# A change to a kernel

A Trainium2 kernel in raw Bass. Each change is traced through the code before it is run; then its result is given, and at the end why.

## The inputs

From the reference program:

~~~python
D_MODEL = 1024
BATCH = 1
SEQ = 1024
DEPTH = 1
DEC_BATCH = 1
DEC_SEQ = 1024
PAST_LEN = 128
HEAD_DIM = 64
HEADS_PER_GROUP = 4
ATTN_PATTERNS = ((128, 1), (512, 4), (2048, 16))
N_ATTN_HEADS = HEADS_PER_GROUP * len(ATTN_PATTERNS)
ATTN_WIDTH = N_ATTN_HEADS * HEAD_DIM
ATTN_OUT_WIDTH = HEADS_PER_GROUP * HEAD_DIM
ROPE_DIM = HEAD_DIM // 4
ROPE_THETA = 500000.0
POOL_WINDOWS = (2, 4, 8, 16)
POOL_WIDTH = D_MODEL // 2
POOL_GROUP = POOL_WIDTH // len(POOL_WINDOWS)
IN_WIDTH = POOL_WIDTH + 3 * ATTN_WIDTH
D_FF = -(-8 * D_MODEL // (3 * 256)) * 256
BLOCK_Q = 64
NORM_EPS = 1e-6
kernel_name = "gated_pool_dilated_attn_encoder"
_drawn_inputs = setup_inputs
def setup_inputs(seed: int = 0) -> dict:
    key = jax.random.key(seed)
    ks = jax.random.split(key, 18)
    f32 = jnp.float32
    def dense(k, shape, fan_in):
        return jax.random.normal(k, shape, f32) * (fan_in ** -0.5)
    def gain(k, shape):
        return 1.0 + 0.05 * jax.random.normal(k, shape, f32)
    return {
        "x_prompt": jax.random.normal(ks[0], (BATCH, SEQ, D_MODEL), f32),
        "x_sample": jax.random.normal(ks[1], (DEC_BATCH, DEC_SEQ, D_MODEL), f32),
        "norm_mix": gain(ks[2], (DEPTH, D_MODEL)),
        "w_in": dense(ks[3], (DEPTH, D_MODEL, IN_WIDTH), D_MODEL),
        "pool_maps": dense(ks[4], (DEPTH, len(POOL_WINDOWS), POOL_GROUP, POOL_GROUP), POOL_GROUP),
        "pool_scale": gain(ks[5], (DEPTH, POOL_WIDTH)),
        "w_up_pool": dense(ks[6], (DEPTH, POOL_WIDTH, D_MODEL), POOL_WIDTH),
        "w_up_attn": dense(ks[7], (DEPTH, ATTN_OUT_WIDTH, D_MODEL), ATTN_OUT_WIDTH),
        "w_gate": dense(ks[8], (DEPTH, D_MODEL, 2 * D_MODEL), D_MODEL),
        "b_gate": 0.02 * jax.random.normal(ks[9], (DEPTH, 2 * D_MODEL), f32),
        "w_out": dense(ks[10], (DEPTH, D_MODEL, D_MODEL), D_MODEL),
        "norm_ffn": gain(ks[11], (DEPTH, D_MODEL)),
        "w_ffn_gate": dense(ks[12], (DEPTH, D_MODEL, D_FF), D_MODEL),
        "w_ffn_up": dense(ks[13], (DEPTH, D_MODEL, D_FF), D_MODEL),
        "w_ffn_down": dense(ks[14], (DEPTH, D_FF, D_MODEL), D_FF),
        "norm_final": gain(ks[15], (D_MODEL,)),
    }
def setup_inputs(seed=0):
    import zlib
    import numpy as np
    out = dict(_drawn_inputs(seed))
    spreads = {}
    factors = {'b_gate': 8.0}
    for name, (base, spread) in spreads.items():
        noise = np.random.default_rng([zlib.crc32(name.encode()), seed]).standard_normal(out[name].shape)
        drawn = base * np.exp(spread * noise) if base else spread * noise
        out[name] = __import__('jax').numpy.asarray(drawn.astype(out[name].dtype))
    for name, factor in factors.items():
        out[name] = (out[name] * factor).astype(out[name].dtype)
    return out
~~~

## The kernel

This version passes the check below. Parts that the changes do not touch are left out, as marked.

~~~python
from contextlib import ExitStack
import numpy as np
import concourse.bass as bass
from concourse import mybir
F32 = mybir.dt.float32
F32R = mybir.dt.float32r
ALU = mybir.AluOpType
ACT = mybir.ActivationFunctionType
AX_X = mybir.AxisListType.X
P = 128
SEQS, T, D = 2, 1024, 1024
KD = D // P
TT = T // P
H2 = 512
HEAD, HPG, GROUPS = 64, 4, 3
# ... lines 16 to 21 left out
FF_TILES = FF // P
# ... lines 23 to 25 left out
UNITS = 2 * TT
# ... lines 27 to 34 left out
N_QK, N_VP = 6, GROUPS
# ... lines 36 to 39 left out
N_PAIRS = FF0 + FF_PAIRS
FRONT = 7 * FF0
N_PROD = 7 * N_PAIRS
KC = FF_TILES // 2
DOWN = (("A11", 0, True, ((0, 0),)), ("S1", 1, True, ((1, 1),)), ("S2", 0, False, ((0, 1),)),
# ... lines 45 to 52 left out
FINAL = (0, 2, 4, 6, 1, 3, 5, 7)
# ... lines 54 to 81 left out
N2_AFTER = {8 + v: [v - 1] for v in range(1, 8)}
N2_AFTER.update({17: [7, 8], 18: [9, 10], 19: [11, 12], 20: [13, 14]})
# ... lines 84 to 91 stand in the diff
    "s_full": N_UNITS, "s_read": N_UNITS, "negmax_ready": N_UNITS, "p_ready": N_UNITS, "pt_full": N_UNITS,
    "pt_ready": N_UNITS, "o_full": N_UNITS, "o_ready": N_UNITS,
# ... lines 94 to 97 left out
    "y_sum": TT, "yhi_ready": TT, "y_ready": TT, "wo_hi_ready": N_WO, "wo_ready": N_WO, "wo_used": 21,
    "out_full": OUT_ADDS, "x_added": OUT_ADDS + 32,
# ... lines 100 to 106 stand in the diff
                 "va_in0": 6, "va_in1": 6, "gst_stored0": 2 * N_SPILL, "gst_stored1": 2 * N_SPILL,
                 "rec_in0": 4, "rec_in1": 4, "wu_in0": 8, "wu_in1": 8, "gl_in0": 4, "gl_in1": 4,
                 "wo_in0": N_WO // 2, "wo_in1": N_WO // 2, "ff_stored0": 36, "ff_stored1": 30,
                 "a12_stored0": 6, "a12_stored1": 5})
DMA_SEMS.update({f"v_stored{g}": 4 for g in range(GROUPS)})
# ... lines 112 to 117 left out
def due(name, s, n):
    step = 16 if name in DMA_SEMS else 1
    return (s * PER_SEQ[name] + n) * step
# ... lines 121 to 135 left out
def chunks(g, b):
    lo, wid, tiles, _ = window(g, b)
    at = [v_tokens(g)[v] for v in tiles]
    assert min(at)[0] == lo and sum(n for _, n in at) == wid
    return [(first - lo, n) for first, n in at]
class Chain:
    def __init__(self, eng, sem):
        self.eng, self.sem, self.n = eng, sem, 0
    def link(self, ins):
        self.n += 1
        ins.then_inc(self.sem, 1)
        self.eng.wait_ge(self.sem, self.n)
def encoder(nc, x, w_in, maps, w_up_pool, w_up_attn, w_gate, w_out, w_fg, w_fu, w_fd,
# ... lines 149 to 151 left out
    with ctx:
        def sem(name):
            return ctx.enter_context(nc.semaphore(name))
        base = 16512
        def at(name, offset, shape, dt=F32):
            return nc.alloc_sbuf_tensor_at(name, [P] + shape, dt, offset=base + offset)
        SP_ = 28672
        S = at("S", 0, [4, 7, 2, 4, P], F32R)
        XR = 4 * SP_
        WR = XR + 32768
        WX = WR + 36864
        SR = WX + 20480
# ... lines 164 to 174 stand in the diff
        t_lo = [at(f"t_lo{r}", WR + 18432 + 4096 * r, [H2], F32R) for r in range(RING)]
# ... lines 176 to 183 stand in the diff
        V = [at(f"V_att{r}", XR + 16384 + 4608 * r, [9, P]) for r in range(2)]
        prob, probT = at("prob", XR + 25600, [2, 2, 256]), at("probT", XR + 29696, [4, P])
        gst = [at(f"gst{r}", WX + 2048 * r, [H2]) for r in range(2)]
        Uh, pw0, pw1 = (at(name, WX + 4096 + 2112 * n, [H2 + 16]) for n, name in enumerate(("Uh", "pw0", "pw1")))
        pool_hi, pool_lo = at("pool_hi", WX + 6208, [H2], F32R), at("pool_lo", WX + 8320, [H2], F32R)
# ... lines 189 to 206 left out
        wo_hi = [at(f"wo_hi{r}", o, [D], F32R) for r, o in enumerate(wo_at)]
        wo_lo = [at(f"wo_lo{r}", o + 4096, [D], F32R) for r, o in enumerate(wo_at)]
        xn2 = [at(f"xn2_{p}", WR + 16384 * (1 - p % 2), [2, D]) for p in range(4)]
        mixed2 = [[at(f"mixed2_{p}_{c}", o + 2048 * c, [4, P]) for c in range(4)]
                  for p, o in enumerate((S3_ + 4096, S2_, S3_ + 4096, WR + 8192))]
# ... lines 212 to 218 stand in the diff
        d_at = (WR + 8192, WR + 12288, WX + 8192, WX + 12288)
# ... lines 220 to 225 stand in the diff
            o = off[0]
            off[0] = o + (n + 31) // 32 * 32
# ... lines 228 to 235 stand in the diff
        ps = ctx.enter_context(nc.psum_tensor("ps", [P, 8, H2], F32))
# ... lines 237 to 249 stand in the diff
            [sems[f"{name}{r}"] for r in range(2)] for name in (
                "wraw_in", "qk_stored", "qa_in", "va_in", "gst_stored", "rec_in", "wu_in", "gl_in", "wo_in",
# ... lines 252 to 265 left out
        def half(h):
            return slice(h * H2, (h + 1) * H2)
        x_t = x.rearrange("s (t p) d -> s t p d", p=P)
        out_t = out.rearrange("s (t p) d -> s t p d", p=P)
        block = ctx.enter_context(nc.Block())
        @block.sync
        def _(sp):
# ... lines 273 to 278 left out
            def pair_columns(n):
# ... lines 280 to 291 left out
                return (w, P * i), (w, P * (i + KC))
            def load_pair(s, n):
                for j, (w, c) in enumerate(pair_columns(n)):
                    sp.dma_start(wraw_of(n)[:, :, j, :], w[:, :, c:c + P]).then_inc(wraw_in[n % 2], 16)
# ... lines 296 to 321 stand in the diff
                sp.dma_start(v_rows[g, half(h), P * j:P * j + P].rearrange("(b p) c -> p b c", p=P), vst[c][:, :, :]
                             ).then_inc(v_stored[g], 16)
            def store_spill(s, n, c):
# ... lines 325 to 328 left out
                    sp.wait_ge(sums_done, due("sums_done", s, 5 * n + 2 + c))
# ... lines 330 to 336 stand in the diff
            def load_v(s, p):
                g, c = p // 2, slice(P * (p % 2), P * (p % 2 + 1))
                dst, src = V[p % 2], v_rows[g][:, c]
                if p < 2:
                    sp.wait_ge(v_stored[0], due("v_stored0", s, 4))
                    sp.wait_ge(qk_ready, due("qk_ready", s, 24))
# ... lines 343 to 345 left out
                if g == 0:
                    sp.dma_start(dst[:, 0:7, :], src[RADIUS:T - RADIUS, :].rearrange("(j p) c -> p j c", p=P)
                                 ).then_inc(va_in[p % 2], 16)
                    sp.dma_start(dst[0:RADIUS, 7, :], src[0:RADIUS, :]).then_inc(va_in[p % 2], 16)
                    sp.dma_start(dst[0:RADIUS, 8, :], src[T - RADIUS:T, :]).then_inc(va_in[p % 2], 16)
# ... lines 351 to 362 left out
            def load_channels(s, e):
# ... lines 364 to 371 left out
                dst, src = (Uh[:, 8:8 + H2 + 8], slice(0, H2 + 8)) if h == 0 else (Uh[:, 0:8 + H2], slice(H2 - 8, T))
# ... lines 373 to 423 left out
            def load_rows(s, m):
# ... lines 425 to 429 left out
                sp.wait_ge(t_ready, due("t_ready", s, max(m - 3, N_PROD - 7)))
                if o == 0 and k == 0:
                    sp.wait_ge(prod_done, due("prod_done", s, N_PROD - 6))
                if o == 0 and k == 2:
                    sp.wait_ge(t_ready, due("t_ready", s, N_PROD - 1))
# ... lines 435 to 438 left out
                if o == 5:
                    sp.wait_ge(t_made, due("t_made", s, PAIR_SUMS + 2 * KC + k + 1))
                sp.dma_start(R[r][k][:, :], w_fd_r[c * KC + k][:, half(j)]).then_inc(r_in[q % 4], 16)
            def load_part(s, m):
                o, k = divmod(m - N_PROD, KC)
                r = (m - N_PROD) % 4
                if m >= N_PROD + 4:
# ... lines 446 to 452 stand in the diff
                        sp.wait_ge(t_ready, due("t_ready", s, 7 * n))
                        load_pair(s, n + 1)
# ... lines 455 to 470 left out
                    if m == 7 * SPILL0 + 2:
                        sp.wait_ge(vt_full, due("vt_full", s, 12))
                        sp.dma_start(maps_raw[:, :, :], maps.rearrange("g c d -> c g d")).then_inc(maps_in, 16)
# ... lines 474 to 513 left out
                for op in range(4, N_WO):
                    if op < 8:
                        for t in (2 * op - 8, 2 * op - 7):
                            sp.dma_start(X[:, t, :], x_t[s, t]).then_inc(xr_in, 16)
# ... lines 518 to 523 left out
                for i in range(steps - 1):
                    for n in (FF0 + 2 * i + 2, FF0 + 2 * i + 3):
                        sp.wait_ge(t_ready, due("t_ready", s, 7 * (n - 1)))
# ... lines 527 to 531 left out
                for m in range(N_PROD, N_OPS):
                    load_rows(s, m)
                    load_part(s, m)
                    if m == N_PROD + 3:
# ... lines 536 to 541 stand in the diff
                return ([a[:, c * H2:(c + 1) * H2].rearrange("p (k c) -> p k c", c=P) for a in xs for c in range(2)])
            def mix_first(s, w, p):
                s1, s2 = (mixed1, mixed2)[w][p][0][:, :, :], (mixed1, mixed2)[w][p][1][:, :, :]
                a11, a12, a21, a22 = parts_of([xb[p][0], xb[p][1]] if w == 0 else [xn2[p][:, 0, :], xn2[p][:, 1, :]])
                n = 16 * w + 4 * p
                pool.wait_ge(xn_ready, due("xn_ready", s, 8 * w + 2 * p + 2))
                if w == 0 and p == 2:
                    pool.wait_ge(tr_full, due("tr_full", s, 7))
                if w == 1 and p == 2:
                    pool.wait_ge(tr_full, due("tr_full", s, 35))
                nc.gpsimd.tensor_tensor(s1, a21, a22, ALU.add).then_inc(mix_made, 1)
                pool.wait_ge(mix_made, due("mix_made", s, n + 1))
                nc.gpsimd.tensor_tensor(s2, s1, a11, ALU.subtract).then_inc(mix_made, 1)
            def mix_last(s, w, p):
                s2, s3, s4 = ((mixed1, mixed2)[w][p][c][:, :, :] for c in range(1, 4))
                a11, a12, a21, a22 = parts_of([xb[p][0], xb[p][1]] if w == 0 else [xn2[p][:, 0, :], xn2[p][:, 1, :]])
                n = 16 * w + 4 * p
                nc.gpsimd.tensor_tensor(s3, a11, a21, ALU.subtract).then_inc(mix_made, 1)
                pool.wait_ge(mix_made, due("mix_made", s, n + 2))
                nc.gpsimd.tensor_tensor(s4, a12, s2, ALU.subtract).then_inc(mix_made, 1)
            def low_part(s, m, src):
                pool.wait_ge(thi_ready, due("thi_ready", s, m + 1))
                r = m % RING
                shape = (lambda a: a.rearrange("p (k c) -> p k c", c=P)) if len(src.shape) == 3 else (lambda a: a)
                nc.gpsimd.tensor_tensor(shape(t_lo[r][:, :]), src, shape(t_hi[r][:, :]).bitcast(F32), ALU.subtract
                                        ).then_inc(t_ready, 1)
# ... lines 568 to 611 left out
            def rows_sum(s, o, k):
# ... lines 613 to 616 left out
                if o == 1:
                    loaded(1)
                    pool.wait_ge(t_ready, due("t_ready", s, N_PROD + k + 1))
                    a, b, c = r1, r2, r1
                elif o == 2:
                    loaded(2)
                    pool.wait_ge(t_ready, due("t_ready", s, N_PROD + KC + k + 1))
                    a, b, c = r1, r3, r1
                elif o == 4:
                    pool.wait_ge(t_made, due("t_made", s, PAIR_SUMS + k + 1))
                    a, b, c = r2, r3, r2
                else:
                    pool.wait_ge(t_ready, due("t_ready", s, N_PROD + 2 * KC + k + 1))
                    a, b, c = r1, r3, r1
                nc.gpsimd.tensor_tensor(a, b, c, ALU.subtract).then_inc(t_made, 1)
# ... lines 632 to 638 left out
            def out_low(s, op):
                pool.wait_ge(wo_hi_ready, due("wo_hi_ready", s, op + 1))
                if op == 0:
                    pool.wait_ge(wu_ready, due("wu_ready", s, TT))
                r = SLOT_OF[op]
# ... lines 644 to 650 stand in the diff
                    mix_last(s, 0, p)
                for n in range(FF0):
# ... lines 653 to 677 left out
                for m in range(N_PROD, N_OPS):
                    o, k = divmod(m - N_PROD, KC)
                    o_next, k_next = divmod(m + 1 - N_PROD, KC)
                    if o_next in (1, 2, 4):
                        rows_sum(s, o_next, k_next)
# ... lines 683 to 688 stand in the diff
                    if m == N_PROD + 2:
                        third_sum(s, i)
                    if m == N_PROD + 3:
                        fourth_sum(s, i)
        @block.tensor
        def _(pe):
# ... lines 695 to 704 left out
            def part_transposes(s, w, fs):
                made = {"S1": 1, "S2": 2, "S3": 3, "S4": 4}
                for f in fs:
                    p, q = divmod(f, 7)
                    part = TR_ORDER[q]
                    b = TR_BANK[28 * w + f]
                    low, high = ((xb[p][0], xb[p][1]) if w == 0 else (xn2[p][:, 0, :], xn2[p][:, 1, :]))
                    m = (mixed1, mixed2)[w][p]
                    src = {"A11": low[:, 0:H2], "A12": low[:, H2:D], "A22": high[:, H2:D]}
                    pe.wait_ge(xn_ready, due("xn_ready", s, 8 * w + 2 * p + 2))
                    if part in made:
                        pe.wait_ge(mix_made, due("mix_made", s, 16 * w + 4 * p + made[part]))
                    bank_read(b)
                    for k in range(4):
                        tile = m[made[part] - 1][:, k, :] if part in made else src[part][:, k * P:(k + 1) * P]
                        ins = nc.tensor.transpose(ps[:, b, k * P:(k + 1) * P], tile, ident_sb[:, :])
                    ins.then_inc(tr_full, 1)
                    last[b] = ("s_ready", s, 28 * w + f + 1)
            def scores(s, unit):
                g, p, b = unit // UNITS, unit // TT, unit % TT
                lo, wid, _, _ = window(g, b)
# ... lines 726 to 864 left out
            def down_products(s, m):
                o, k = divmod(m - N_PROD, KC)
                part, group, begins, _ = DOWN[o]
                pe.wait_ge(t_ready, due("t_ready", s, m + 1))
                pe.wait_ge(d_ready, due("d_ready", s, m - N_PROD + 1))
                slot, d = m % RING, (m - N_PROD) % 4
                for t in range(4):
# ... lines 872 to 875 left out
                    ins = three(ps[:, b, :], y, (t_hi[slot][:, :], t_lo[slot][:, :]), begins and k == 0, k == KC - 1)
                    if t == 3:
                        ins.then_inc(prod_done, 1)
                    elif k == KC - 1:
                        ins.then_inc(down_full, 1)
# ... lines 881 to 887 stand in the diff
                        if m in VT_AFTER:
# ... lines 889 to 900 left out
                for t in OUT_ROUNDS[-1][0]:
                    for visit in range(len(VISITS) - 3, len(VISITS)):
                        out_products(s, visit, (t,))
                        part_transposes(s, 1, N2_LAST[t, visit])
                part_transposes(s, 1, range(N2_DONE, 28))
                for n in range(FF0, N_PAIRS):
                    for m in range(7 * n, 7 * n + 7):
                        pair_product(s, m)
# ... lines 909 to 914 stand in the diff
                             (edge_sb[:, :, :], edge)):
                act.dma_start(dst, src).then_inc(const_in, 16)
# ... lines 917 to 919 left out
            def stats(s, n, t, x_now, squares):
                nc.scalar.activation(squares[:, :], x_now, ACT.Square, accum_out=ss[:, t:t + 1]).then_inc(ss_ready, 1)
                act.wait_ge(ss_ready, due("ss_ready", s, n))
                nc.scalar.activation(std[:, t:t + 1], ss[:, t:t + 1], ACT.Sqrt,
                                     bias=eps[:, :], scale=1.0 / D).then_inc(std_ready, 1)
# ... lines 925 to 938 stand in the diff
            def operand_hi(s, m):
                r = m % RING
                if s or m >= RING:
                    act.wait_ge(prod_done, due("prod_done", s, max(m - RING + 1, 0)))
                dst = t_hi[r][:, :]
                if m >= N_PROD:
# ... lines 945 to 949 left out
                    else:
                        act.wait_ge(t_made, due("t_made", s, PAIR_SUMS + KC * (0, 0, 1, 1, 2, 0, 3)[o] + k + 1))
                else:
# ... lines 953 to 956 left out
                    if made:
                        act.wait_ge(t_made, due("t_made", s, 4 * n + made))
                    src = (w[:, 0:4, 0, :], t2[:, :, :], w[:, 4:8, 0, :], w[:, 0:4, 1, :], t1[:, :, :],
                           w[:, 4:8, 0, :], w[:, 4:8, 1, :])[o]
                    dst = blocks(dst)
                    if n == FF0 and o < RING:
                        act.wait_ge(tr_full, due("tr_full", s, 28 + N2_DONE))
                nc.scalar.copy(dst, src).then_inc(thi_ready, 1)
# ... lines 965 to 973 left out
            def first_result(s, n):
                act.wait_ge(prod_done, due("prod_done", s, 7 * n + 3))
                if n < SPILL0:
# ... lines 977 to 979 left out
                    dst = vT[0][:, :]
                else:
                    dst = gst[0][:, :]
# ... lines 983 to 992 left out
            def exp_unit(s, unit):
                wid = window(unit // UNITS, unit % TT)[1]
                act.wait_ge(negmax_ready, due("negmax_ready", s, unit + 1))
                for h in range(2):
                    ins = nc.scalar.activation(prob[:, unit % 2, h, 0:wid], masked[:, h, 0:wid], ACT.Exp,
                                               bias=o_st[:, unit % 4, 2 * HEAD + h:2 * HEAD + h + 1],
                                               scale=HEAD ** -0.5,
                                               accum_out=o_st[:, unit % 4, 2 * HEAD + 2 + h:2 * HEAD + 3 + h])
# ... lines 1001 to 1047 left out
            def sigmoid(s, j, a):
                r = j % 2
                act.wait_ge(gl_in[r], due(f"gl_in{r}", s, j // 2 + 1))
                nc.scalar.activation(gl[r][:, a, :], gl[r][:, a, :], ACT.Sigmoid,
                                     bias=b_g[:, 8 * a + j:8 * a + j + 1]).then_inc(sig_ready, 1)
# ... lines 1053 to 1073 left out
            def silu(s, n, c):
                h, j = RESULTS[c]
                i = (n - FF0) // 2
                if c == 0:
                    act.wait_ge(prod_done, due("prod_done", s, 7 * n + 3))
# ... lines 1079 to 1083 left out
                nc.scalar.activation(act_f[i % 2][:, j, h, :], ps[:, bank0(n) + c, :], ACT.Silu).then_inc(silu_done, 1)
# ... lines 1085 to 1092 left out
            def part_hi(s, m):
                d = m - N_PROD
                act.wait_ge(d_in[d % 4], due(f"d_in{d % 4}", s, d // 4 + 1))
                if d in (2, 3):
                    act.wait_ge(t_ready, due("t_ready", s, N_PROD))
                elif d > 3:
                    act.wait_ge(prod_done, due("prod_done", s, m - 3))
# ... lines 1100 to 1117 stand in the diff
                operand_hi(s, 2)
                for m in range(FRONT):
                    n, o = divmod(m, 7)
# ... lines 1121 to 1138 left out
                    if m == 7 * SPILL0 + 3:
                        round_maps(s)
# ... lines 1141 to 1146 stand in the diff
                        merge_scale(s, (m - MERGE0) // 6, [(m - MERGE0) % 2])
                    if m == MERGE0 + 4:
# ... lines 1149 to 1158 left out
                for j in range(TT):
# ... lines 1160 to 1168 left out
                    if j == 4:
                        act.dma_start(gain2[:, :], norm_ffn.partition_broadcast(P)).then_inc(gffn_in, 16)
# ... lines 1171 to 1199 left out
                for m in range(N_PROD, N_OPS):
                    o, k = divmod(m - N_PROD, KC)
                    if m + 4 < N_OPS:
                        part_hi(s, m + 4)
                        operand_hi(s, m + 4)
# ... lines 1205 to 1219 stand in the diff
            chain = Chain(dve, dve_chain)
            V_ = nc.vector
            def blocks(a):
                return a.rearrange("p (k c) -> p k c", c=P)
            def normed(s, n, t, out, src, gain, ready):
                dve.wait_ge(std_ready, due("std_ready", s, n))
# ... lines 1226 to 1235 stand in the diff
                if t == 4:
# ... lines 1237 to 1243 stand in the diff
                    n, part = 28 * w + f, PARTS.index(TR_ORDER[q])
                    dve.wait_ge(shi_ready, due("shi_ready", s, n + 1))
                    V_.tensor_tensor(S[:, p, part, 1, :, :], blocks(ps[:, TR_BANK[n], :]),
                                     S[:, p, part, 0, :, :].bitcast(F32), ALU.subtract).then_inc(s_ready, 1)
# ... lines 1248 to 1262 left out
            def after_product(s, m):
# ... lines 1264 to 1270 left out
                dve.wait_ge(prod_done, due("prod_done", s, m + 1))
# ... lines 1272 to 1284 left out
            def rope_job(s, n, c):
# ... lines 1286 to 1289 left out
                else:
                    dve.wait_ge(prod_done, due("prod_done", s, 7 * n + 3))
                if job:
                    dve.wait_ge(qk_ready, due("qk_ready", s, job))
# ... lines 1294 to 1308 stand in the diff
                _, wid, _, m = window(unit // UNITS, unit % TT)
                dve.wait_ge(s_full, due("s_full", s, unit + 1))
                if unit == 0:
                    dve.wait_ge(v_stored[GROUPS - 1], due(f"v_stored{GROUPS - 1}", s, 4))
                    dve.wait_ge(mask_in, due("mask_in", s, 2))
# ... lines 1314 to 1324 left out
            def window_sums(s, e):
                g, h = POOL_JOBS[e]
                dve.wait_ge(uh_in, due("uh_in", s, e + 1))
# ... lines 1328 to 1348 left out
            def merge_differences(s, batch):
# ... lines 1350 to 1354 left out
                for g in range(GROUPS):
                    ins = V_.tensor_tensor(heads(d3[:, g, :]), heads(mn[:, :]), neg[g], ALU.subtract)
                ins.then_inc(diff_ready, 1)
            def merge_coefficients(s, batch):
# ... lines 1359 to 1361 left out
                for g in range(GROUPS):
                    ins = V_.tensor_tensor(heads(wden[:, g, :]), heads(e3[:, g, :]), dens[g], ALU.mult)
# ... lines 1364 to 1422 left out
            def times(s, n, c):
# ... lines 1424 to 1428 left out
                else:
                    dve.wait_ge(prod_done, due("prod_done", s, 7 * n + 3))
                a = act_f[i % 2][:, j, h, :]
                V_.tensor_tensor(a, a, ps[:, bank0(n) + c, :], ALU.mult).then_inc(ff_done, 1)
            def part_low(s, m):
                d = m - N_PROD
                dve.wait_ge(dhi_ready, due("dhi_ready", s, d + 1))
                V_.tensor_tensor(d_lo[d % 4][:, :], d_raw[d % 4][:, :], d_hi[d % 4][:, :].bitcast(F32), ALU.subtract
                                 ).then_inc(d_ready, 1)
            def add_quarter(s, o, which):
                _, group, _, quarters = DOWN[o]
                h, n = quarters[which]
                for t in range(4):
                    if t == 3:
                        dve.wait_ge(prod_done, due("prod_done", s, N_PROD + KC * (o + 1)))
# ... lines 1444 to 1447 left out
                    xs = X[:, 2 * t + h, half(n)]
# ... lines 1449 to 1466 stand in the diff
                    n, o = divmod(m - 1, 7)
# ... lines 1468 to 1473 stand in the diff
                    if stage == 0:
# ... lines 1475 to 1528 left out
                for m in range(N_PROD, N_OPS):
# ... lines 1530 to 1534 left out
                    if m + 4 < N_OPS:
# ... lines 1536 to 1546 stand in the diff
    cos, sin = np.cos(ang.astype(np.float64)).T, np.sin(ang.astype(np.float64)).T
    rope = np.zeros((P, 2, T), np.float32)
    rope[:, 0] = 1.0
# ... lines 1550 to 1563 left out
    return rope, masks.astype(np.float32), diag.astype(np.float32), np.eye(P, dtype=np.float32), edge
# ... lines 1565 to 1567 left out
def kernel(**inputs):
# ... lines 1569 to 1579 left out
    consts = [nc.inline_tensor(c, n).ap() for c, n in zip(constants(), ("rope", "masks", "diag", "ident", "edge"))]
    scratch = nc.dram_tensor("records", (2 * GROUPS, T, REC), F32, kind="Internal").ap()
    qk_rows = nc.dram_tensor("qk_rows", (N_QK, P, 2, T), F32, kind="Internal").ap()
    v_rows = nc.dram_tensor("v_rows", (GROUPS, T, HPG * HEAD), F32, kind="Internal").ap()
# ... lines 1584 to 1591 left out
~~~

## The check

Each version is built for the chip and then run in the instruction-level simulator with its race detector on. The run must end, and the outputs must be finite and agree with the reference within bounds. A version can fail by a data race, a semaphore race, a deadlock, NaN or inf, wrong values, a read of memory that it has not written, or a refusal by the build. The simulator fills memory that was never written with NaN and refuses most reads of bytes that still belong to an earlier tile. The race detector takes semaphore waits and drains, with what follows from them, as order. Queue order serves between TensorE's matmuls and transposes, except in the row-tile case below; on another engine it does not order a compute instruction's write after an earlier compute instruction's read, whatever the distance. It also counts as data races, when nothing orders them, two engines on one PSUM bank and 32-partition quadrant, reads included; two matmuls from different row tiles of one tiling mode into one bank and quadrant; and two Pool instructions in which different Q7 cores both read or both write the same 16 partitions, the cores being counted from each operand's start partition. A wait on an engine's compute instruction covers its earlier compute instructions. Most reads of SBUF or PSUM bytes last written under another tensor's name are refused, padding included.

## Change 1, to the kernel above

~~~diff
--- before.py
+++ after.py
@@ -84,8 +84,10 @@
 N2_LAST = {(t, 21 + v): [15 + 3 * n + v] for n, t in enumerate(OUT_ROUNDS[-1][0]) for v in range(3)}
 N2_DONE = 21
 TR_BANK = [4 + f % 4 for f in range(28)] + [6 + f % 2 for f in range(7)] + [4 + f % 4 for f in range(21)]
+EARLY = {1: (0, 1, 2), 2: (3, 4), 3: (5, 6), 4: (7, 8), 5: (9, 10), 6: (11, 12), 7: (13,), 9: (14, 15), 10: (16,)}
+EARLY_DONE = 17
 PER_SEQ = {
-    "ss_ready": 24, "std_ready": 24, "xn_ready": 16, "mix_made": 32, "tr_full": 56, "shi_ready": 56, "s_ready": 56,
+    "ssx_ready": 8, "stdx_ready": 8, "ss_ready": 16, "std_ready": 16, "xn_ready": 16, "mix_made": 32, "tr_full": 56, "shi_ready": 56, "s_ready": 56,
     "t_made": PAIR_SUMS + 4 * KC, "thi_ready": N_OPS, "t_ready": N_OPS, "prod_done": N_OPS,
     "p1_copied": N_PAIRS, "sums_done": 5 * N_PAIRS,
     "rope_read": 24, "qk_ready": 24, "c11_copied": N_VP + N_SPILL, "vt_full": 12, "vst_ready": 12,
@@ -100,7 +102,7 @@
     "silu_done": 2 * FF_PAIRS, "ff_done": 2 * FF_PAIRS, "ff_mixed": 2 * FF_PAIRS,
     "dhi_ready": 7 * KC, "d_ready": 7 * KC, "down_full": 21, "fin_ready": TT,
 }
-DMA_SEMS = {"tab_in": 1, "mask_in": 2, "gmix_in": 1, "gffn_in": 1, "gfin_in": 1, "out_stored": TT, "maps_in": 1,
+DMA_SEMS = {"tab_in": 2, "godd_in": 1, "mask_in": 2, "gmix_in": 1, "gffn_in": 1, "gfin_in": 1, "even_stored": 4, "odd_stored": 4, "maps_in": 1,
             "uh_in": 8, "mix_stored": 8, "xr_in": TT}
 DMA_SEMS.update({f"x_in{p}": 2 for p in range(4)})
 DMA_SEMS.update({"wraw_in0": 42, "wraw_in1": 40, "qk_stored0": 6, "qk_stored1": 6, "qa_in0": 3, "qa_in1": 3,
@@ -164,11 +166,11 @@
         X = at("X", XR, [TT, D])
         S2_, S3_ = 2 * SP_, 3 * SP_
         xb = [[at(f"xb{p}_{e}", o + (4096 if p < 3 else 8192) * e, [D]) for e in range(2)]
-              for p, o in enumerate((S3_, S3_ + 8192, S3_, XR))]
+              for p, o in enumerate((S2_ + 4096, S2_ + 12288, S3_, XR))]
         mixed1 = [[at(f"mixed1_{p}_{c}", o, [4, P]) for c, o in enumerate(os)] for p, os in enumerate((
-            [S3_ + 16384 + 2048 * c for c in range(4)], [S2_ + 4096 + 2048 * c for c in range(4)],
-            [S3_ + 16384 + 2048 * c for c in range(4)], [XR + 16384, XR + 18432, XR + 24576, XR + 26624]))]
-        gain1, squares1 = at("gain1", S3_ + 24576, [D]), at("squares1", S2_, [D])
+            [S3_ + 8192 + 2048 * c for c in range(4)], [S2_ + 20480 + 2048 * c for c in range(4)],
+            [S3_ + 8192 + 2048 * c for c in range(4)], [XR + 16384, XR + 18432, XR + 24576, XR + 26624]))]
+        gain1, squares1 = at("gain1", S3_ + 24576, [D]), at("squares1", S3_ + 20480, [D])
         wraw_front = [at(f"wraw{r}", WR + 8192 * r, [8, 2, P]) for r in range(2)]
         wraw_ff = [at(f"wraw_ff{r}", o, [8, 2, P]) for r, o in enumerate((WX + 8192, WX))]
         t_hi = [at(f"t_hi{r}", WR + 16384 + 4096 * r, [H2], F32R) for r in range(RING)]
@@ -176,8 +178,9 @@
         t_front = [at("t1", WR + 32768, [4, P]), at("t2", WR + 34816, [4, P])]
         t_ff = [at("t1_ff", WX + 16384, [4, P]), at("t2_ff", WX + 18432, [4, P])]
         u2, v1 = [at(f"u2_{r}", SR + 2048 * r, [H2]) for r in range(2)], at("v1", SR + 4096, [H2])
-        qkst = [at(f"qkst{r}", XR + 8192 * r, [2, T]) for r in range(2)]
-        rope_sb, r_s = at("rope_sb", XR + 16384, [2, T]), at("rope_t", XR + 25600, [H2])
+        qkst = [[at(f"qkst{r}_{j}", XR + o, [T]) for j, o in enumerate(os)]
+                for r, os in enumerate(((16384, 24576), (4096, 12288)))]
+        rope_cos, rope_sin, r_s = at("rope_cos", XR, [T]), at("rope_sin", XR + 8192, [T]), at("rope_t", WX + 12288, [H2])
         vT = [at(f"vT{c}", WX + 4096 + 2048 * c, [H2]) for c in range(4)]
         vst = [at(f"vst{c}", WX + o, [4, P]) for c, o in enumerate((0, 2048, 12288, 14336))]
         qk = [at(f"qk_att{r}", XR + 8192 * r, [2, T]) for r in range(2)]
@@ -212,7 +215,7 @@
         gain2, squares2 = at("gain2", SR, [D]), at("squares2", S3_, [D])
         act_f = [at(f"act_f{r}", WR + 8192 * r, [2, 2, H2]) for r in range(2)]
         comb = [at(f"comb{c}", WR + 32768 + 2048 * c, [H2]) for c in range(2)]
-        r_at = [[0, 2048, WX + 16384, WX + 18432, SR, SR + 2048, SR + 4096] + [WR + 2048 * n for n in range(4)],
+        r_at = [[S2_, S2_ + 2048, WX + 16384, WX + 18432, SR, SR + 2048, SR + 4096] + [WR + 2048 * n for n in range(4)],
                 [4096 + 2048 * k for k in range(KC)], [4096 + 22528 + 2048 * k for k in range(KC)]]
         R = [[at(f"R{r}_{k}", o, [H2]) for k, o in enumerate(r_at[r])] for r in range(3)]
         d_raw = [at(f"d_raw{r}", WX + 2048 * r, [H2]) for r in range(4)]
@@ -220,6 +223,7 @@
         d_hi = [at(f"d_hi{r}", o, [H2], F32R) for r, o in enumerate(d_at)]
         d_lo = [at(f"d_lo{r}", o + 2048, [H2], F32R) for r, o in enumerate(d_at)]
         g_fin, squares3 = at("g_fin", WR + 32768, [D]), at("squares3", S3_ + 16384, [D])
+        g_odd, squares4 = at("g_odd", WX + 4096, [D]), at("squares4", WX, [D])
         off = [SR + 6144]
         def small(name, shape):
             n = int(np.prod(shape)) * 4
@@ -228,8 +232,9 @@
             return at(name, o, shape)
         ident_sb = small("ident_sb", [P])
         p_scale, b_g, edge_sb = small("p_scale", [4]), small("b_g", [16]), small("edge_sb", [4, 16])
-        zero, eps = small("zero", [1]), small("eps", [1])
+        eps = small("eps", [1])
         ss, std, rstd, mx = small("ss", [TT]), small("std", [TT]), small("rstd", [TT]), small("mx", [2])
+        ssx, stdx, rstdx = small("ssx", [TT]), small("stdx", [TT]), small("rstdx", [TT])
         mn, den, rden = (small(name, [16]) for name in ("mn", "den", "rden"))
         d3, e3, wden = (small(name, [3, 16]) for name in ("d3", "e3", "wden"))
         assert base + off[0] <= nc.sbuf_usable_end
@@ -237,13 +242,13 @@
         eps_set, const_in, dve_chain, maps_hi_ready, mixed_maps = (
             sem(n) for n in ("eps_set", "const_in", "dve_chain", "maps_hi_ready", "mixed_maps"))
         sems = {name: sem(name) for name in PER_SEQ}
-        (ss_ready, std_ready, xn_ready, mix_made, tr_full, shi_ready, s_ready, t_made, thi_ready, t_ready, prod_done,
+        (ssx_ready, stdx_ready, ss_ready, std_ready, xn_ready, mix_made, tr_full, shi_ready, s_ready, t_made, thi_ready, t_ready, prod_done,
          p1_copied, sums_done, rope_read, qk_ready, vt_full, vst_ready, s_full, s_read,
          negmax_ready, p_ready, pt_full, pt_ready, o_full, o_ready, pooled_ready, pool_hi_ready, pool_ready, mix_full,
          mix_read, mix_hi_ready, mixed_ready, diff_ready, weight_ready, coef_ready, scaled, merged, mt_full, mhi_ready,
          mT_ready, wu_hi_ready, wu_ready, up_full, sig_ready, a_read, b_read, y_sum, yhi_ready, y_ready, wo_hi_ready,
          wo_ready, wo_used, out_full, x_added, silu_done, ff_done, ff_mixed, dhi_ready, d_ready, down_full, fin_ready,
-         tab_in, mask_in, gmix_in, gffn_in, gfin_in, out_stored, maps_in, uh_in, mix_stored, xr_in) = (
+         tab_in, godd_in, mask_in, gmix_in, gffn_in, gfin_in, even_stored, odd_stored, maps_in, uh_in, mix_stored, xr_in) = (
             sems[name] for name in PER_SEQ if not name[-1].isdigit() and name != "c11_copied")
         c11_copied = sems["c11_copied"]
         (wraw_in, qk_stored, qa_in, va_in, gst_stored, rec_in, wu_in, gl_in, wo_in, ff_stored, a12_stored) = (
@@ -296,26 +301,32 @@
             def load_tokens(s, p):
                 for e in range(2):
                     sp.dma_start(xb[p][e][:, :], x_t[s, p + 4 * e]).then_inc(x_in[p], 16)
-            def first_norm(s):
-                if s:
-                    sp.wait_ge(prod_done, due("prod_done", s, 0))
+            def first_tokens(s):
                 load_tokens(s, 0)
                 sp.dma_start(gain1[:, :], norm_mix.partition_broadcast(P)).then_inc(gmix_in, 16)
                 load_tokens(s, 1)
-                load_pair(s, 0)
-                sp.wait_ge(tr_full, due("tr_full", s, 7))
+                if s == 0:
+                    load_pair(s, 0)
                 load_tokens(s, 2)
+            def last_tokens(s):
                 if s:
-                    sp.wait_ge(out_stored, due("out_stored", s, 0))
+                    sp.wait_ge(even_stored, due("even_stored", s, 0))
                 load_tokens(s, 3)
+                if s:
+                    sp.wait_ge(t_ready, due("t_ready", s, 0))
+                    load_pair(s, 0)
+                    sp.wait_ge(d_ready, due("d_ready", s, 0))
+                    sp.dma_start(g_odd[:, :], norm_final.partition_broadcast(P)).then_inc(godd_in, 16)
+                    sp.wait_ge(prod_done, due("prod_done", s, 0))
                 load_pair(s, 1)
                 sp.wait_ge(tr_full, due("tr_full", s, 28))
-                sp.dma_start(rope_sb[:, :, :], rope).then_inc(tab_in, 16)
+                for dst, n in ((rope_cos, 0), (rope_sin, 1)):
+                    sp.dma_start(dst[:, :], rope[:, n, :]).then_inc(tab_in, 16)
                 for dst, src in ((masks_sb[:, :, :], masks), (diag_sb[:, :], diag)):
                     sp.dma_start(dst, src).then_inc(mask_in, 16)
             def store_qk(s, p, j):
                 sp.wait_ge(qk_ready, due("qk_ready", s, 4 * p + 3 + j))
-                sp.dma_start(qk_rows[p, :, j, :], qkst[p % 2][:, j, :]).then_inc(qk_stored[p % 2], 16)
+                sp.dma_start(qk_rows[p, :, j, :], qkst[p % 2][j][:, :]).then_inc(qk_stored[p % 2], 16)
             def store_v(s, g, c):
                 h, j = RESULTS[c]
                 sp.wait_ge(vst_ready, due("vst_ready", s, 4 * g + c + 1))
@@ -330,7 +341,9 @@
                 sp.dma_start(sp_rows[2 * (n - SPILL0) + j][:, half(h)], gst[c % 2][:, :]).then_inc(gst_stored[c % 2], 16)
             def load_qk(s, p):
                 if p < 2:
-                    sp.wait_ge(qk_stored[p], due(f"qk_stored{p}", s, 6))
+                    sp.wait_ge(qk_ready, due("qk_ready", s, 24))
+                    for r in range(2):
+                        sp.wait_ge(qk_stored[r], due(f"qk_stored{r}", s, 6))
                 else:
                     sp.wait_ge(s_full, due("s_full", s, 8 * (p - 1)))
                 sp.dma_start(qk[p % 2][:, :, :], qk_rows[p]).then_inc(qa_in[p % 2], 16)
@@ -446,7 +459,9 @@
                     sp.wait_ge(d_ready, due("d_ready", s, m - N_PROD - 3))
                 sp.dma_start(d_raw[r][:, :], d_rows[PARTS.index(DOWN[o][0]), k]).then_inc(d_in[r], 16)
             for s in range(SEQS):
-                first_norm(s)
+                if s == 0:
+                    first_tokens(s)
+                last_tokens(s)
                 for m in range(FRONT):
                     n, o = divmod(m, 7)
                     if o == 0 and 1 <= n < FF0 - 1:
@@ -536,6 +551,9 @@
                         store_products(s, steps - 1)
                     if m == N_PROD + 4:
                         store_sums(s, steps - 1)
+                    if m == N_PROD + 3 * KC and s + 1 < SEQS:
+                        sp.wait_ge(prod_done, due("prod_done", s, N_PROD))
+                        first_tokens(s + 1)
         @block.gpsimd
         def _(pool):
             def parts_of(xs):
@@ -644,7 +662,7 @@
                 nc.gpsimd.tensor_tensor(wo_lo[r][:, :], wo_raw[op % 2][:, :], wo_hi[r][:, :].bitcast(F32), ALU.subtract
                                         ).then_inc(wo_ready, 1)
             for s in range(SEQS):
-                for p in range(4):
+                for p in range(3 if s else 0, 4):
                     mix_first(s, 0, p)
                     if p == 3:
                         low_part(s, 0, wraw_of(0)[:, 0:4, 0, :])
@@ -683,6 +701,10 @@
                     low_part(s, m, rows_of(o, k))
                     if o == 5:
                         rows_sum(s, 5, k)
+                    if o == 6 and s + 1 < SEQS and k in (1, 5, 9):
+                        mix_first(s + 1, 0, k // 4)
+                    if o == 6 and s + 1 < SEQS and k in (3, 7, 10):
+                        mix_last(s + 1, 0, k // 4 if k < 10 else 2)
                     i = FF_PAIRS // 2 - 1
                     if m == N_PROD + 1:
                         first_sums(s, i)
@@ -881,7 +903,7 @@
                     if k == KC - 1:
                         last[b] = ("x_added", s, ADDED_BY[o + 1] - 4 + t + 1)
             for s in range(SEQS):
-                part_transposes(s, 0, range(28))
+                part_transposes(s, 0, range(EARLY_DONE if s else 0, 28))
                 for n in range(FF0):
                     for m in range(7 * n, 7 * n + 7):
                         pair_product(s, m)
@@ -909,6 +931,9 @@
                     pair_banks(s, n)
                 for m in range(N_PROD, N_OPS):
                     down_products(s, m)
+                    o, k = divmod(m - N_PROD, KC)
+                    if o == 6 and s + 1 < SEQS:
+                        part_transposes(s + 1, 0, EARLY.get(k, ()))
         @block.scalar
         def _(act):
             for dst, src in ((ident_sb[:, :], ident), (p_scale[:, :], pool_scale), (b_g[:, :], b_gate),
@@ -925,14 +950,22 @@
             def first_stats(s, p):
                 act.wait_ge(x_in[p], due(f"x_in{p}", s, 2))
                 for e in range(2):
-                    stats(s, 2 * p + e + 1, 2 * p + e, xb[p][e][:, :], squares1)
+                    t = slice(2 * p + e, 2 * p + e + 1)
+                    nc.scalar.activation(squares1[:, :], xb[p][e][:, :], ACT.Square, accum_out=ssx[:, t]
+                                         ).then_inc(ssx_ready, 1)
+                    act.wait_ge(ssx_ready, due("ssx_ready", s, 2 * p + e + 1))
+                    nc.scalar.activation(stdx[:, t], ssx[:, t], ACT.Sqrt, bias=eps[:, :], scale=1.0 / D
+                                         ).then_inc(stdx_ready, 1)
             def second_stats(s, t):
                 act.wait_ge(x_added, due("x_added", s, 2 * t + 2))
-                stats(s, TT + t + 1, t, X[:, t, :], squares2)
+                stats(s, t + 1, t, X[:, t, :], squares2)
             def part_his(s, w, fs):
                 for f in fs:
                     p, q = divmod(f, 7)
                     n = 28 * w + f
+                    if s and n == 0:
+                        act.wait_ge(t_made, due("t_made", s, 0))
+                        act.wait_ge(t_ready, due("t_ready", s - 1, N_PROD + 6 * KC))
                     act.wait_ge(tr_full, due("tr_full", s, n + 1))
                     nc.scalar.copy(S[:, p, PARTS.index(TR_ORDER[q]), 0, :, :], blocks(ps[:, TR_BANK[n], :])
                                    ).then_inc(shi_ready, 1)
@@ -1100,18 +1133,19 @@
                 nc.scalar.copy(d_hi[d % 4][:, :], d_raw[d % 4][:, :]).then_inc(dhi_ready, 1)
             def final_stats(s, n):
                 act.wait_ge(x_added, due("x_added", s, ADDED_BY[6] if n < 4 else ADDED_BY[6] + n - 3))
-                stats(s, 2 * TT + n + 1, FINAL[n], X[:, FINAL[n], :], squares3)
+                stats(s, TT + n + 1, FINAL[n], X[:, FINAL[n], :], squares3 if n < 4 else squares4)
             def store_out(s, n):
                 act.wait_ge(fin_ready, due("fin_ready", s, n + 1))
-                act.dma_start(out_t[s, FINAL[n]], X[:, FINAL[n], :]).then_inc(out_stored, 16)
+                act.dma_start(out_t[s, FINAL[n]], X[:, FINAL[n], :]).then_inc((even_stored, odd_stored)[n // 4], 16)
             for s in range(SEQS):
-                first_stats(s, 0)
-                first_stats(s, 1)
-                part_his(s, 0, range(7))
-                first_stats(s, 2)
-                part_his(s, 0, range(7, 14))
-                first_stats(s, 3)
-                part_his(s, 0, range(14, 21))
+                if s == 0:
+                    first_stats(s, 0)
+                    first_stats(s, 1)
+                    part_his(s, 0, range(7))
+                    first_stats(s, 2)
+                    part_his(s, 0, range(7, 14))
+                    first_stats(s, 3)
+                    part_his(s, 0, range(14, 21))
                 operand_hi(s, 0)
                 part_his(s, 0, range(21, 28))
                 operand_hi(s, 1)
@@ -1141,6 +1175,10 @@
                     e, stage = pool_step(m)
                     if stage == 2:
                         round_pooled(s, e)
+                    if s and m < 4:
+                        final_stats(s - 1, 4 + m)
+                    if s and 2 <= m < 6:
+                        store_out(s - 1, 2 + m)
                     if m in (MERGE0, MERGE0 + 6):
                         merge_weights(s, (m - MERGE0) // 6)
                     if m in (MERGE0 + 2, MERGE0 + 3, MERGE0 + 8, MERGE0 + 9):
@@ -1205,15 +1243,27 @@
                     if o == 2 and k == 0:
                         act.wait_ge(ff_stored[0], due("ff_stored0", s, 36))
                         act.dma_start(g_fin[:, :], norm_final.partition_broadcast(P)).then_inc(gfin_in, 16)
-                    if o == 6 and 2 <= k < 6:
-                        final_stats(s, k - 2)
-                    if o == 6 and 6 <= k < 10:
-                        store_out(s, k - 6)
-                for n in range(4, TT):
-                    final_stats(s, n)
-                for n in range(4, TT):
-                    store_out(s, n)
-            act.wait_ge(out_stored, due("out_stored", SEQS, 0))
+                    if o == 5 and s + 1 < SEQS and k in (1, 3):
+                        first_stats(s + 1, k // 2)
+                    if o == 6 and k == 1 and s + 1 < SEQS:
+                        first_stats(s + 1, 2)
+                    if o == 6 and s + 1 < SEQS:
+                        part_his(s + 1, 0, EARLY.get(k - 1, ()))
+                    if o == 6 and k in (2, 3, 6, 7):
+                        final_stats(s, (2, 3, 6, 7).index(k))
+                    if o == 6 and k in (5, 6, 9, 10):
+                        store_out(s, (5, 6, 9, 10).index(k))
+                if s + 1 < SEQS:
+                    part_his(s + 1, 0, range(EARLY_DONE - 1, 18))
+                    first_stats(s + 1, 3)
+                    part_his(s + 1, 0, range(18, 21))
+                else:
+                    for n in range(4, TT):
+                        final_stats(s, n)
+                    for n in range(4, TT):
+                        store_out(s, n)
+            act.wait_ge(even_stored, due("even_stored", SEQS, 0))
+            act.wait_ge(odd_stored, due("odd_stored", SEQS, 0))
         @block.vector
         def _(dve):
             nc.vector.memset(eps[:, :], EPS).then_inc(eps_set, 1)
@@ -1226,10 +1276,14 @@
                 chain.link(V_.reciprocal(rstd[:, t:t + 1], std[:, t:t + 1]))
                 V_.scalar_tensor_tensor(out=out, in0=src, scalar=rstd[:, t:t + 1], in1=gain[:, :],
                                         op0=ALU.mult, op1=ALU.mult).then_inc(ready, 1)
-            def first_norm(s, p):
-                for e in range(2):
-                    t = 2 * p + e
-                    normed(s, t + 1, t, xb[p][e][:, :], xb[p][e][:, :], gain1, xn_ready)
+            def first_norm(s, t):
+                if t == 0:
+                    dve.wait_ge(gmix_in, due("gmix_in", s, 1))
+                x = xb[t // 2][t % 2][:, :]
+                dve.wait_ge(stdx_ready, due("stdx_ready", s, t + 1))
+                chain.link(V_.reciprocal(rstdx[:, t:t + 1], stdx[:, t:t + 1]))
+                V_.scalar_tensor_tensor(out=x, in0=x, scalar=rstdx[:, t:t + 1], in1=gain1[:, :],
+                                        op0=ALU.mult, op1=ALU.mult).then_inc(xn_ready, 1)
             def second_norm(s, t):
                 if t == 0:
                     dve.wait_ge(gffn_in, due("gffn_in", s, 1))
@@ -1237,7 +1291,7 @@
                     dve.wait_ge(tr_full, due("tr_full", s, 35))
                 if t == 6:
                     dve.wait_ge(tr_full, due("tr_full", s, 42))
-                normed(s, TT + t + 1, t, xn2[t // 2][:, t % 2, :], X[:, t, :], gain2, xn_ready)
+                normed(s, t + 1, t, xn2[t // 2][:, t % 2, :], X[:, t, :], gain2, xn_ready)
             def part_los(s, w, fs):
                 for f in fs:
                     p, q = divmod(f, 7)
@@ -1294,15 +1348,17 @@
                 else:
                     dve.wait_ge(s_ready, due("s_ready", s, 28))
                 r_c, r_sh = ps[:, 4, :], ps[:, 5, :]
-                V_.tensor_tensor(r_c, ps[:, c, :], rope_sb[:, 0, half(h)], ALU.mult)
+                V_.tensor_tensor(r_c, ps[:, c, :], rope_cos[:, half(h)], ALU.mult)
                 V_.stream_shuffle(r_sh, ps[:, c, :], partner).then_inc(rope_read, 1)
                 dve.wait_ge(rope_read, due("rope_read", s, job + 1))
-                chain.link(V_.tensor_tensor(r_s[:, :], r_sh, rope_sb[:, 1, half(h)], ALU.mult))
+                chain.link(V_.tensor_tensor(r_s[:, :], r_sh, rope_sin[:, half(h)], ALU.mult))
+                if s and n == 1 and c == 0:
+                    dve.wait_ge(odd_stored, due("odd_stored", s, 0))
                 if n > 1:
                     dve.wait_ge(qk_stored[n % 2], due(f"qk_stored{n % 2}", s, 2 * (n // 2)))
                 d = DIL[n // 2]
                 w = H2 // d
-                V_.tensor_tensor(qkst[n % 2][:, j, :].rearrange("p (r i) -> p r i", r=d)[:, :, h * w:(h + 1) * w],
+                V_.tensor_tensor(qkst[n % 2][j][:, :].rearrange("p (r i) -> p r i", r=d)[:, :, h * w:(h + 1) * w],
                                  r_c.rearrange("p (i r) -> p r i", r=d), r_s[:, :].rearrange("p (i r) -> p r i", r=d),
                                  ALU.add).then_inc(qk_ready, 1)
             def softmax_unit(s, unit):
@@ -1449,18 +1505,22 @@
                     V_.tensor_tensor(xs, xs, ps[:, 4 * group + t, :], ALU.add).then_inc(x_added, 1)
             def final_norm(s, n):
                 t = FINAL[n]
-                normed(s, 2 * TT + n + 1, t, X[:, t, :], X[:, t, :], g_fin, fin_ready)
+                if n == 4 and s + 1 < SEQS:
+                    dve.wait_ge(godd_in, due("godd_in", s + 1, 1))
+                normed(s, TT + n + 1, t, X[:, t, :], X[:, t, :], g_fin if n < 4 or s + 1 == SEQS else g_odd, fin_ready)
             for s in range(SEQS):
-                dve.wait_ge(gmix_in, due("gmix_in", s, 1))
-                first_norm(s, 0)
-                first_norm(s, 1)
-                part_los(s, 0, range(7))
-                first_norm(s, 2)
-                part_los(s, 0, range(7, 14))
-                first_norm(s, 3)
-                part_los(s, 0, range(14, 28))
+                if s == 0:
+                    for t in range(4):
+                        first_norm(s, t)
+                    part_los(s, 0, range(7))
+                    for t in (4, 5):
+                        first_norm(s, t)
+                    part_los(s, 0, range(7, 14))
+                    for t in (6, 7):
+                        first_norm(s, t)
+                    part_los(s, 0, range(14, 28))
                 dve.wait_ge(const_in, 16 * 4)
-                dve.wait_ge(tab_in, due("tab_in", s, 1))
+                dve.wait_ge(tab_in, due("tab_in", s, 2))
                 for m in range(FRONT + 1):
                     if m:
                         after_product(s, m - 1)
@@ -1468,6 +1528,8 @@
                     if m and n < N_QK and o in (2, 4, 5, 6):
                         rope_job(s, n, (2, 4, 5, 6).index(o))
                     unit = m - ATT0
+                    if s and 1 <= m < 5:
+                        final_norm(s - 1, 3 + m)
                     if 0 <= unit < N_UNITS:
                         softmax_unit(s, unit)
                     e, stage = pool_step(m)
@@ -1536,11 +1598,23 @@
                         part_low(s, m + 4)
                     if o == 6 and k == 2:
                         dve.wait_ge(gfin_in, due("gfin_in", s, 1))
-                    if o == 6 and 3 <= k < 7:
-                        final_norm(s, k - 3)
+                    if o == 5 and s + 1 < SEQS and 3 <= k < 7:
+                        first_norm(s + 1, k - 3)
+                    if o == 6 and s + 1 < SEQS and k in (3, 4):
+                        first_norm(s + 1, k + 1)
+                    if o == 6 and k in (3, 4, 7, 8):
+                        final_norm(s, (3, 4, 7, 8).index(k))
+                    if o == 6 and s + 1 < SEQS:
+                        part_los(s + 1, 0, EARLY.get(k - 1, ()))
                 add_quarter(s, 6, 0)
-                for n in range(4, TT):
-                    final_norm(s, n)
+                if s + 1 < SEQS:
+                    part_los(s + 1, 0, range(EARLY_DONE - 1, 18))
+                    for t in (6, 7):
+                        first_norm(s + 1, t)
+                    part_los(s + 1, 0, range(18, 28))
+                else:
+                    for n in range(4, TT):
+                        final_norm(s, n)
 def constants():
     inv = (THETA ** (-np.arange(ROPE_HALF, dtype=np.float32) / ROPE_HALF)).astype(np.float32)
     ang = np.arange(T, dtype=np.float32)[:, None] * inv[None, :]
~~~

### Trace

1. Hunks in order.
 - `EARLY`, `EARLY_DONE = 17`; `ss_ready`/`std_ready` drop to 16; new `ssx_ready`, `stdx_ready`.
 - `out_stored` splits into `even_stored`/`odd_stored` (4 each); `godd_in` is new; `tab_in` becomes 2.
 - `xb`, `mixed1`, `squares1` move; `qkst` and rope tables split by tile; `rope_t` goes to WX+12288.
 - `R[0][0..1]` go to S2; `g_odd`, `squares4` are new; `zero` goes; `ssx`, `stdx`, `rstdx` come; unpack lists follow.
 - SP: `first_tokens`/`last_tokens`; `load_qk` waits.
 - Pool, PE, ACT, DVE: the next sequence's norm, mixes and transposes 0..16 run inside down product o=6; odd final norms move into the next front.

2. Layout. SP_=28672, so S2=57344, S3=86016, XR=114688, WR=147456, WX=184320, SR=204800.
 - `xb0` is S2+4096..12288, `xb1` S2+12288..20480, `mixed1[1]` S2+20480..28672.
 - `xb2` is S3..8192, `mixed1[0]`/`[2]` S3+8192..16384, `squares3` S3+16384, `squares1` S3+20480, `gain1` S3+24576. No overlap except `mixed1[0]`/`[2]`.
 - `xb3` is X tiles 0 and 2; `mixed1[3]` is tiles 4 and 6. These are even tiles only.

3. Space. Base 16512 + SR 204800 + 6144 = 227456. Smalls: ident 512, p_scale 32, b_g 64, edge 256, eps 32, four stats 128, three new 96, mn/den/rden 192, d3/e3/wden 576, in all 1888. The end is 229344, under 224 KiB = 229376 by 32 bytes. The exact value of `sbuf_usable_end` is not printed; growth is 64 bytes. No printed line reads the removed `zero`; lines left out cannot be checked.

4. Unpacking. `PER_SEQ` now begins ssx, stdx, ss, std; the tuple does too. `tab_in, godd_in, mask_in ... gfin_in, even_stored, odd_stored, maps_in` follows dict order. Names agree.

5. `R[0][0..1]` at S2..S2+4096 covers S[2] part 0. Does its load beat a PE read? At o=0, k=0 SP waits `prod_done` N_PROD-6, the first product of the last pair. The old address was part 0 of S[0] with the same wait, and a product runs over all p of one part. The part used first is the one freed, assuming the part order that the old address already needed.

6. Early loads. At m == N_PROD+3·KC SP waits `due("prod_done", s, N_PROD)`: all pair products have read S, so S2+4096 upward and S3 are free; R0 ends at S2+4096. `squares1` is written by ACT only after `x_in`, hence after that wait. KC=11.

7. Does an early S write hit live R rows? R1 is 4096..26624, R2 26624..49152. `part_his` with `s and n == 0` waits all `t_made` of the old sequence and `t_ready` N_PROD+6·KC, so low parts of o=0..5 and the last `rows_sum(s, 5, k)` are done. `low_part` waits `thi_ready`, so ACT's own reads are covered as well. Operand o=6 uses the result of `rows_sum` 5, written to r1, evidently R0. R0[0..1] lie in S[2], first written for f=14, which PE transposes after product k=9; that product waited `t_ready` past k=0,1, and ACT waits `tr_full` 15. Ordered. S[2] also covers `xb0`, `xb1`, `mixed1[1]`, read by f≤13, earlier on PE. S[3] is written from f=21; `tr_full` 22 needs `xn_ready` 8, hence the last `gain1` read.

8. PSUM. Transposes 0..16 use banks 4..7 while o=6 accumulates. Is o=6 in group 1? The tail of `DOWN` is left out. The printed entries alternate 0, 1, 0, and the row sums fit a Winograd order in which o=6 opens group 0. This is inferred, not printed. `bank_read` then waits `x_added` from o=5, whose adds must precede `final_stats` at k=2.

9. Cycle trial. ACT at loop k, up to k=6, needs product k (`part_hi(s, m + 4)` waits m+1). k=1: PE after product 1 transposes 0..2; it needs `xn_ready` 2 (DVE in o=5) and any mix from Pool k=1, whose `low_part` needs ACT loop k=-3. ACT k=2 copies 0..2, DVE k=2 subtracts. PE k=2, f=4, bank 4 needs `s_ready` of f=0 from DVE k=2, which needs ACT k=2. No cycle. k=3: f=6 needs its S part from Pool k=3, served by ACT k=-1. k=9: f=14,15 need `xn_ready` 6; DVE norms 4 and 5 at k=3,4, and their stats at ACT k=1. `mix_first` p=2 waits `tr_full` 7 before reusing `mixed1[0]`. k=10: PE does 16; ACT and DVE reach only `EARLY[9]`, then `range(16, 18)`, then 18..20 on ACT and 18..27 on DVE. The first six `mix_made` pairs keep the order 0,1,2.

10. Sequence 1 start. SP waits `even_stored` 64; ACT issued those at k=5,6,9,10, so `xb3` arrives. `load_pair(1, 0)` writes WR..8192 (R0 k=7..10) after all `t_ready`. `g_odd` at WX+4096 covers `d_raw[2..3]`; `d_ready` all done. `wraw1` covers `d_hi[0..1]`; `prod_done` waited. Pool's `low_part(1, 0)` waits ACT's `operand_hi`, which needs only f≤20, none from `mixed1[3]`.

11. Odd finals. ACT m=0..3 runs n=4..7, DVE m=1..4, stores m=2..5. `rope_job` n=1, c=0 (m=10) waits `odd_stored`. Until then `rope_cos`/`rope_sin` (tiles 0, 2) and `qkst[0]` (tiles 4, 6) avoid odd tiles; `qkst[1]` is tiles 1, 3. Where `masks_sb` and `diag_sb` lie is left out. `ss` counts: second 1..8, final 9..16, and deferred 13..16 precede the next second stats. `g_fin` shares WR+32768 with `t1`/`t2`: Pool's `mix_first` p=3 waits `xn_ready` 8, issued by DVE after finals 0..3.

12. `rope_t` at WX+12288 meets `d_hi[3]` (read by finished products) and later `vst[2]`, first used from pair 6, after the last rope job at pair 5. The lines that write `vst` are left out. `squares4` at WX meets `d_raw[0..1]`; `x_added` from DVE follows its `part_low`.

13. `load_qk`: `qk_att0` covers `rope_cos` and half of `qkst[1]`; it now waits `qk_ready` 24 and both `qk_stored`. The moved buffers are matched by these waits.

14. Weighing: no fault is found. The riskiest access is ACT's early copy into S[0] over R rows, closed by `act.wait_ge(t_ready, due("t_ready", s - 1, N_PROD + 6 * KC))`. Residual doubt: the group of o=6, masks placement, 32 bytes of space. The forecast is a pass.

Verdict before the run: it passes the check (chance of passing: 80 in 100).

### Result

The version deadlocked.

~~~text
DeadlockException: Deadlock detected!
simulate(): machine quiescent with 30 timeline(s) still parked — deadlock:
  core 0 I-12398: parked on SemWait { wait: SyncWait { sync_type: semaphore, id: 119, ant_name: Some("sums_done"), wait_mode: sem_ge_imm, wait_value: Some(207), wait_reg: None }, receive_overhead_ns: 29 }
  core 0 I-1242: parked on SemWait { wait: SyncWait { sync_type: semaphore, id: 121, ant_name: Some("qk_ready"), wait_mode: sem_ge_imm, wait_value: Some(27), wait_reg: None }, receive_overhead_ns: 0 }
  core 0 I-21945: parked on SemWait { wait: SyncWait { sync_type: semaphore, id: 168, ant_name: Some("fin_ready"), wait_mode: sem_ge_imm, wait_value: Some(5), wait_reg: None }, receive_overhead_ns: 4 }
  core 0 I-26587: parked on SemWait { wait: SyncWait { sync_type: semaphore, id: 170, ant_name: Some("godd_in"), wait_mode: sem_ge_imm, wait_value: Some(32), wait_reg: None }, receive_overhead_ns: 11 }
  core 0 I-3642: parked on SemWait {
~~~

## Trying a fix

The line of I-26587 parks on godd_in >= 32. The message is cut at I-3642. In `final_norm`, `due("godd_in", s + 1, 1)` with s = 0 gives (1 * 1 + 1) * 16 = 32. `last_tokens` loads `g_odd` only under `if s:`, so two sequences issue one load, worth 16. The vector engine therefore never makes the fifth final norm: I-21945 wants fin_ready 5, and I-1242 wants qk_ready 27, which is 24 + 3 of sequence 1. The sums_done 207 of I-12398 likely follows too. The change's new wait set this off. It has to count loads: the one that `final_norm(s, 4)` needs is number s + 1, hence `due("godd_in", s, 1)`. A load in sequence 0 would serve no reader. The other new counts, such as gmix_in and odd_stored, are raised in both sequences.

~~~diff
--- before.py
+++ after.py
@@ -1507,5 +1507,5 @@
                 t = FINAL[n]
                 if n == 4 and s + 1 < SEQS:
-                    dve.wait_ge(godd_in, due("godd_in", s + 1, 1))
+                    dve.wait_ge(godd_in, due("godd_in", s, 1))
                 normed(s, TT + n + 1, t, X[:, t, :], X[:, t, :], g_fin if n < 4 or s + 1 == SEQS else g_odd, fin_ready)
             for s in range(SEQS):
~~~

The only load raises godd_in to 16, and the wait now asks for exactly 16, so the deferred norms, their stores and the rope jobs behind `odd_stored` can go on. No buffer or space total changes. The risk is a second fault in sequence 1 that the deadlock hid: reuse of `g_odd`, `squares4` or `rope_t` by `vT` and `vst`, or the left-out placement of the masks. Those look ordered by later products, so a pass is more likely than not. Chance of passing: 77 in 100.

The patched version passed the check.

The run confirms the cause: with a target of 16 both sequences finish with right values and no race, though the patched version was not run on a chip. The patch cures the fault. The wait still holds the deferred norms until `g_odd` has landed, and the change keeps all its overlaps. Nothing is given up, and the printed code shows no other place to mend. The try lists `gmix_in` among the new counts, but that semaphore and its count of 1 were there before; the change only moves its load and the wait on it. The sums_done part stays a guess at left-out lines.

## Why change 1 failed

The deciding rule is the code's own: `return (s * PER_SEQ[name] + n) * step` presumes that every earlier sequence raised its full count. Before the change all final norms read `g_fin`, whose load raises `gfin_in` in each sequence, so that presumption held. A chip would hang too: the Trainium skill, "Debugging Trainium Hangs", lists unsatisfiable semaphore waits as a usual cause (not run).

The trace in hindsight. Step 11 went wrong, and step 10, whose overlaps hold, left the count out. Step 10 followed the `g_odd` load for overlap only, and step 11 scheduled the odd finals without computing the target of `dve.wait_ge(godd_in, due("godd_in", s + 1, 1))`. That the wait would be met was assumed. Step 4 had checked the order of the name `godd_in` in the tuple, not its counts. Step 1 also slipped, without bearing on the hang: it puts the early norms inside o=6, whereas `if o == 5 and s + 1 < SEQS and 3 <= k < 7:` runs the first four in o=5, as step 9 says. Step 9's search for a cycle covered only the early work of the down products, so step 14's claim that no fault was found had no test of this wait behind it.

The printed code sufficed: totalling the loads under `if s:` and comparing them with the target would have shown the hang. The patched version's pass shows no second fault behind this one. The arithmetic of steps 2, 3 and 13 recounts correctly. Step 8's group of o=6 stayed an inference.

To carry over. When a change adds a semaphore whose increments are skipped in some sequences, total the increments actually issued and compare them with each wait's target from a helper such as `due`, which assumes an equal count in every sequence.
